# A change to a kernel

A Trainium2 kernel in raw Bass. Each change is traced through the code before it is run; then its result is given, and at the end why.

## The inputs

From the reference program:

~~~python
D_MODEL = 1024
BATCH = 1
SEQ = 2048
DEPTH = 1
DEC_BATCH = 1
DEC_SEQ = 32
PAST_LEN = 4096
CHUNK = 64
Q_BLOCK = 2 * CHUNK
HEAD_DIM = 64
D_R = D_MODEL // 2
D_F = D_MODEL - D_R
D_MIX = D_R + D_F
RWKV_HEADS = D_R // HEAD_DIM
FOX_HEADS = D_F // HEAD_DIM
DECAY_LORA = 64
A_LORA = 64
G_LORA = 128
RWKV_COLS = 3 * D_R + DECAY_LORA + A_LORA + G_LORA
FOX_COLS = 3 * D_F + FOX_HEADS + D_F
IN_COLS = RWKV_COLS + FOX_COLS
SHIFT = 2
N_EXPERTS = 32
N_GROUPS = 4
EXPERTS_PER_GROUP = N_EXPERTS // N_GROUPS
TOP_K = 2
D_EXPERT = D_MODEL // 2
MOE_BLOCK = 128
ALPHA = (2 * DEPTH) ** 0.25
BETA = (8 * DEPTH) ** -0.25
FORGET_BIAS = 3.0
LN_EPS = 1e-5
GN_EPS = 64e-5
QK_EPS = 1e-6
SCALE = HEAD_DIM ** -0.5
kernel_name = 'hybrid_rwkv7_fox_grouped_moe_stream_step'
~~~

The reference program's inputs, by name, type and shape:

~~~text
x_prompt: float32 [1, 2048, 1024]
x_sample: float32 [1, 32, 1024]
cache_fox_k: float32 [1, 1, 4096, 8, 64]
cache_fox_v: float32 [1, 1, 4096, 8, 64]
cache_fox_logf: float32 [1, 1, 4096, 8]
state_rwkv: float32 [1, 1, 8, 64, 64]
state_rwkv_shift: float32 [1, 1, 1, 1792]
w_in: float32 [1, 1024, 3848]
rwkv_mu: float32 [1, 1792]
rwkv_w0: float32 [1, 512]
rwkv_w2: float32 [1, 64, 512]
rwkv_a0: float32 [1, 512]
rwkv_a2: float32 [1, 64, 512]
rwkv_g2: float32 [1, 128, 512]
rwkv_k_k: float32 [1, 512]
rwkv_k_a: float32 [1, 512]
rwkv_r_k: float32 [1, 8, 64]
rwkv_lnx_w: float32 [1, 512]
rwkv_lnx_b: float32 [1, 512]
fox_b_f: float32 [1, 8]
fox_q_g: float32 [1, 64]
fox_k_g: float32 [1, 64]
w_out: float32 [1, 1024, 1024]
ln1_g: float32 [1, 1024]
ln1_b: float32 [1, 1024]
ln2_g: float32 [1, 1024]
ln2_b: float32 [1, 1024]
router_w: float32 [1024, 32]
router_b: float32 [32]
moe_w1: float32 [1, 32, 1024, 512]
moe_w3: float32 [1, 32, 1024, 512]
moe_w2: float32 [1, 32, 512, 1024]
~~~

## The kernel

This version passes the check below. Parts that the changes do not touch are left out, as marked.

~~~python
from contextlib import ExitStack
import concourse.bass as bass
from concourse import mybir
F32 = mybir.dt.float32
I32 = mybir.dt.int32
U32 = mybir.dt.uint32
ALU = mybir.AluOpType
ACT = mybir.ActivationFunctionType
AX_X = mybir.AxisListType.X
P = 128
D = 1024
KD = D // P
SEQ = 2048
NEW = 32
PAST = 4096
NT = SEQ // P
TILES = NT + 1
ROWS = TILES * P
HEADS = 8
DH = 64
DG = HEADS * DH
# ... lines 22 to 26 left out
EXPERTS = 32
GROUPS = 4
PER_GROUP = EXPERTS // GROUPS
DE = D // 2
TOKENS = SEQ + NEW
HALF_ROWS = P // 2
HALF_BLOCKS = (2 * TOKENS + EXPERTS * (HALF_ROWS - 1)) // HALF_ROWS
BLOCKS = HALF_BLOCKS // 2
ALPHA = 2.0 ** 0.25
LN_EPS = 1e-5
GN_EPS = 64e-5
QK_EPS = 1e-6
# ... lines 39 to 44 stand in the diff
        assert len(set(names)) == len(names)
    def begin(self, eng):
        eng.nop().then_inc(self.sem, self.ahead * len(self.names))
    def done(self, name):
        assert self.names[self.at % len(self.names)] == name, (self.names[self.at % len(self.names)], name)
        self.at += 1
        return self.sem, 1
    def after(self, name, t):
        return self.sem, (t + self.ahead) * len(self.names) + self.names.index(name) + 1
def hold(eng, sem):
    eng.sem_inc(sem, 1)
def begin_stores(eng, stored, per_tile=16):
# ... lines 57 to 60 left out
        for slot in (0, 1):
            tile(2 * j + slot, slot, j)
    tile(NT, 0, NT // 2, **last)
def constants(nc, ctx):
    keep = {}
    def sb(name, shape, dt=F32):
        keep[name] = ctx.enter_context(nc.sbuf_tensor(name, shape, dt))
        return keep[name]
    ready = ctx.enter_context(nc.semaphore("constants_ready"))
    keep["constants_ready"] = ready
    ident, ones, upto, before, after = (sb(n, [P, P]) for n in ("ident", "ones", "upto", "before", "after"))
    halves, causal = sb("halves", [P, P]), sb("causal", [P, P])
    sb("expert_id", [P, EXPERTS])
    sb("group_of", [P, EXPERTS])
    sb("expert", [P, TILES, 2])
    sb("logits", [P, TILES, EXPERTS])
    sb("gate", [P, TILES, 2])
    sb("rank", [P, TILES, 2])
    sb("counts", [P, EXPERTS])
    sb("row", [P, TILES, 2], I32)
    sb("frame_of", [P, BLOCKS], I32)
# ... lines 82 to 109 left out
            step(pool.tensor_copy(keep["expert_id"][:, :], ids[:, 0, :]))
            step(pool.tensor_copy(keep["group_of"][:, :], ids[:, 1, :]))
# ... lines 112 to 118 left out
def fox_projection(nc, io, keep):
    with ExitStack() as ctx:
        def sb(name, shape, dt=F32):
            return ctx.enter_context(nc.sbuf_tensor(name, shape, dt))
        def sem(name):
            return ctx.enter_context(nc.semaphore(name))
        psum = [ctx.enter_context(nc.psum_tensor(f"fp{b}", [P, 512], F32)) for b in range(8)]
        X, Q, K, V, G, S, T = psum[0:2], psum[2], psum[3], psum[4], psum[5], psum[6], psum[7]
# ... lines 127 to 129 left out
        bf = sb("f_bf", [P, HEADS])
# ... lines 131 to 161 left out
        block = ctx.enter_context(nc.Block())
# ... lines 163 to 206 left out
        def _(pool):
            pool.wait_ge(*xpe.after("xT1", NT - 2))
            pool.memset(x[:, 0, :], 0.0).then_inc(pool_ready, 1)
# ... lines 210 to 356 left out
        def sb(name, shape, dt=F32):
            return ctx.enter_context(nc.sbuf_tensor(name, shape, dt))
        def sem(name):
            semaphores.append(nc.alloc_semaphore(name=name))
            return semaphores[-1]
        PA, PB, CA, CB = (ctx.enter_context(nc.psum_tensor(f"rp_{n}", [P, 2, 512], F32)) for n in ("pa", "pb", "ca", "cb"))
        w = keep["w_rwkv"]
        w2 = sb("r_w2", [P, DG])
# ... lines 365 to 398 left out
        earlier = sb("r_earlier", [P, 2, C])
# ... lines 400 to 409 left out
        pool_held, held, pe_held = sem("r_pool_held"), sem("r_held"), sem("r_pe_held")
# ... lines 411 to 453 left out
        def eight(tile, at=0):
# ... lines 455 to 461 left out
        def over(ap, n=P):
            return ap.unsqueeze(2).broadcast_to([P, ap.shape[1], n])
        CROSSED = [(e, (e + turn) % 2, p) for turn in (0, 1) for p in range(PAIRS) for e in (0, 1)]
        block = ctx.enter_context(nc.Block())
# ... lines 466 to 561 left out
            def tile(t, slot, j, first=False, following=True):
                if isinstance(t, int) and t == NT - 2:
                    eng.wait_ge(*pre.after("xT1", NT - 2))
                    eng.memset(x[:, 0, :], 0.0).then_inc(pad_zeroed, 1)
                if following:
                    prepare(t + 1, 1 - slot, j + slot)
# ... lines 568 to 998 left out
            eng.tensor_tensor(eye[:, :], keep["ident"][:, 0:C], keep["ident"][:, C:P], ALU.add).then_inc(eye_made, 1)
            for c in (0, 1):
                h = half_of(c)
                eng.tensor_copy(earlier[h, 0, :], keep["before"][h, h])
                eng.tensor_copy(earlier[h, 1, :], keep["upto"][h, h])
                eng.tensor_copy(later[h, :], keep["after"][h, h])
# ... lines 1005 to 1045 left out
                    ins = eng.tensor_tensor_scan(out=cum[:, p, 1:P + 1], data0=keep["ones"][:, :], data1=ld[:, p, :],
                                                 initial=0.0, op0=ALU.mult, op1=ALU.add)
# ... lines 1048 to 1098 left out
                def row(m, n=C):
                    return m.unsqueeze(1).broadcast_to([P, HEADS, n])
# ... lines 1101 to 1239 left out
        def sb(name, shape, dt=F32):
            return ctx.enter_context(nc.sbuf_tensor(name, shape, dt))
        def sem(name):
            return ctx.enter_context(nc.semaphore(name))
# ... lines 1244 to 1250 left out
        score = [[ctx.enter_context(nc.psum_tensor(f"a_score{c}{e}", [P, 512], F32)) for e in (0, 1)] for c in (0, 1)]
        turned = [ctx.enter_context(nc.psum_tensor(f"a_turned{b}", [P, 512], F32)) for b in range(3)]
# ... lines 1253 to 1262 left out
        total = sb("a_total", [P, 4, 2, 4])
# ... lines 1264 to 1271 left out
        scored = sem("a_scored")
# ... lines 1273 to 1326 left out
        steps = list(schedule())
# ... lines 1328 to 1370 left out
        block = ctx.enter_context(nc.Block())
# ... lines 1372 to 1589 left out
        def sb(name, shape, dt=F32):
            return ctx.enter_context(nc.sbuf_tensor(name, shape, dt))
        def sem(name):
            return ctx.enter_context(nc.semaphore(name))
        turned = [ctx.enter_context(nc.psum_tensor(f"c_turned{a}", [P, 512], F32)) for a in range(PAIRS)]
        score = [[ctx.enter_context(nc.psum_tensor(f"c_score{s}{g}", [P, 512], F32)) for g in (0, 1)] for s in (0, 1)]
# ... lines 1596 to 1599 left out
        pick = sb("c_pick", [HEADS, 2, P])
# ... lines 1601 to 1609 left out
        total = sb("c_total", [P, 2, 4])
# ... lines 1611 to 1627 left out
        scored = sem("c_scored")
# ... lines 1629 to 1639 left out
        block = ctx.enter_context(nc.Block())
# ... lines 1641 to 1865 left out
def normalise(eng, dve, held, act_after, z, stats, mv, std, t):
    for half in (0, 1):
        ins = eng.bn_stats(stats[:, half, :], z[:, half * 512:(half + 1) * 512])
    ins.then_inc(*dve.done("stats"))
# ... lines 1870 to 1875 left out
    eng.reciprocal(mv[:, 3:4], std).then_inc(*dve.done("rstd"))
    eng.wait_ge(*dve.after("rstd", t))
    eng.tensor_scalar(z, z, mv[:, 0:1], mv[:, 3:4], ALU.subtract, ALU.mult).then_inc(*dve.done("norm"))
def mix(nc, io, keep):
    with ExitStack() as ctx:
        def sb(name, shape, dt=F32):
            return ctx.enter_context(nc.sbuf_tensor(name, shape, dt))
        def sem(name):
            return ctx.enter_context(nc.semaphore(name))
# ... lines 1885 to 1887 left out
        SC = ctx.enter_context(nc.psum_tensor("m_SC", [P, 512], F32))
# ... lines 1889 to 1896 left out
        z = sb("m_z", [P, D])
# ... lines 1898 to 1904 stand in the diff
        held = sem("m_held")
# ... lines 1906 to 1908 left out
        pe = Steps(sem("m_pe_steps"), ["hT0", "hT1", "score"])
        act = Steps(sem("m_act_steps"), ["std", "hT0", "hT1", "score"])
        dve = Steps(sem("m_dve_steps"), ["z0", "z1", "stats", "mv", "eps", "rstd", "norm", "gain", "out"])
# ... lines 1912 to 1921 stand in the diff
            begin_stores(sp, stored)
            def loads(t, slot, x_src, rows=P):
                sp.dma_start(ry[:, slot, :, :], io["ryT"][:, :, bass.ds(t * P, P)].rearrange("a p t -> p a t"))\
                  .then_inc(loaded[slot], 16)
                sp.dma_start(og[:, slot, :], io["og"][bass.ds(t * P, P), :]).then_inc(loaded[slot], 16)
                sp.dma_start(x[0:rows, slot, :], x_src).then_inc(loaded[slot], 16)
            def store(t, slot):
                sp.wait_ge(*dve.after("out", t))
                sp.dma_start(io["h"][bass.ds(t * P, P), :], h[:, slot, :]).then_inc(stored[slot], 16)
            loads(0, 0, io["x_prompt"][0, 0:P, :])
# ... lines 1932 to 1937 stand in the diff
                for slot in (0, 1):
# ... lines 1939 to 1950 left out
        def _(eng):
# ... lines 1952 to 1957 stand in the diff
        def _(eng):
            mpe.begin(eng)
            pe.begin(eng)
            ident = keep["ident"][:, :]
            def product(t, slot, turn):
# ... lines 1963 to 1979 left out
            def tile(t, slot, j):
                eng.wait_ge(*dve.after("out", t))
                for half in (0, 1):
                    eng.wait_ge(*act.after(f"hT{half}", t - 1))
                    for k in range(4):
                        c = 4 * half + k
                        mm = eng.transpose(HT[half][:, k * P:(k + 1) * P], h[:, slot, c * P:(c + 1) * P], ident)
# ... lines 1987 to 1995 stand in the diff
        @block.scalar
        def _(eng):
            mact.begin(eng)
            act.begin(eng)
            def product(t, slot, turn):
                eng.wait_ge(*mpe.after("fT", t))
                eng.wait_ge(*mpe.after("m", t - 1))
                eng.copy(fT[:, :, :], FT[:, :].rearrange("p (a t) -> p a t", a=PAIRS)).then_inc(*mact.done("fT"))
            def tile(t, slot, j):
                eng.wait_ge(*dve.after("eps", t))
                eng.activation(std[:, :], mv[:, 2:3], ACT.Sqrt).then_inc(*act.done("std"))
                for half in (0, 1):
                    eng.wait_ge(*pe.after(f"hT{half}", t))
                    eng.wait_ge(*pe.after("score", t - 1))
# ... lines 2010 to 2019 stand in the diff
            def product(t, slot, turn):
                eng.wait_ge(loaded[slot], 48 * (turn + 1))
                eng.wait_ge(*mpe.after("fT", t - 1))
                eng.tensor_tensor(f[:, :].unsqueeze(1), keep["fy"][:, bass.ds(t, 1), :], og[:, slot, :].unsqueeze(1),
                                  ALU.mult).then_inc(*mdve.done("f"))
            def tile(t, slot, j):
# ... lines 2026 to 2034 left out
                normalise(eng, dve, held, act.after("std", t), z[:, :], stats, mv, std[:, :], t)
                eng.wait_ge(*dve.after("norm", t))
# ... lines 2037 to 2148 stand in the diff
            return ctx.enter_context(nc.sbuf_tensor(name, shape, dt))
        def sem(name):
            return ctx.enter_context(nc.semaphore(name))
        frames = ctx.enter_context(nc.psum_tensor("d_frames", [P, 512], F32))
        ci = sb("d_ci", [P, EXPERTS], I32)
        nb = sb("d_nb", [P, EXPERTS])
        end, first = sb("d_end", [P, EXPERTS]), sb("d_first", [P, EXPERTS])
        N2 = 2 * TILES
        eq = sb("d_eq", [P, N2, EXPERTS])
        base = sb("d_base", [P, N2])
# ... lines 2159 to 2171 stand in the diff
            n = [0]
            def at(ins):
# ... lines 2174 to 2185 stand in the diff
            at(eng.tensor_tensor(eq[:, :, :], eq[:, :, :], first[:, :].unsqueeze(1).broadcast_to([P, N2, EXPERTS]),
                                 ALU.mult))
            at(eng.tensor_reduce(base[:, :], eq[:, :, :], AX_X, ALU.add))
            row = keep["row"][:, :, :].rearrange("p n i -> p (n i)")
# ... lines 2190 to 2196 left out
            for i, by in ((0, -float(BLOCKS)), (1, float(HALF_ROWS))):
                at(eng.scalar_tensor_tensor(out=partf[:, i, :], in0=second[:, :], scalar=by, in1=partf[:, i, :],
# ... lines 2199 to 2241 stand in the diff
            return ctx.enter_context(nc.sbuf_tensor(name, shape, dt))
        def sem(name):
            return ctx.enter_context(nc.semaphore(name))
        KE = DE // P
        XT = [ctx.enter_context(nc.psum_tensor(f"e_XT{b}", [P, 512], F32)) for b in range(2)]
        H1 = ctx.enter_context(nc.psum_tensor("e_H1", [P, 512], F32))
# ... lines 2248 to 2256 stand in the diff
        xT = sb("e_xT", [P, 2, KD, P])
        a = sb("e_a", [P, DE])
# ... lines 2259 to 2271 stand in the diff
        pe = Steps(sem("e_pe_steps"), ["h1", "h3"])
        act = Steps(sem("e_act_steps"), ["a"])
# ... lines 2274 to 2277 left out
        block = ctx.enter_context(nc.Block())
# ... lines 2279 to 2284 left out
        def over_blocks_ahead(eng, body, rest):
# ... lines 2286 to 2292 left out
            rest(BLOCKS - 1, 1, PAIRED - 1)
        def before(s, j):
# ... lines 2295 to 2315 stand in the diff
                    second_row(b + 1, "w1")
# ... lines 2317 to 2322 left out
            def ahead(b, s):
# ... lines 2324 to 2335 stand in the diff
                    ahead(2 * j + s + 2, s)
# ... lines 2337 to 2339 left out
        def _(eng):
            pool.begin(eng)
            def body(b, s, j):
                eng.wait_ge(*xpe.after("xT1", b - 2))
                hold(eng, held)
                eng.tensor_copy(idx[:, s:s + 1], keep["frame_of"][:, bass.ds(b, 1)]).then_inc(*pool.done("idx"))
                eng.wait_ge(*pool.after("idx", b))
                hold(eng, held)
                eng.indirect_dma_start(out=x[:, s, :], out_offset=None, in_=io["h"][:, :],
                                       in_offset=bass.IndirectOffsetOnAxis(ap=idx[:, s:s + 1], axis=0),
                                       bounds_check=ROWS - 1, oob_is_err=False).then_inc(x_loaded[s], 16)
            over_blocks(eng, body)
        @block.tensor
        def _(eng):
# ... lines 2354 to 2356 left out
            ident = keep["ident"][:, :]
# ... lines 2358 to 2366 left out
            def loaded(name, b, s, j):
                eng.wait_ge(first_loaded[name][s], 16 * (j + 1))
                eng.wait_ge(second_loaded[name], 16 * (b + 1))
            def product(name, b, s, j, place):
                w, out = {"h1": (w1, H1), "h3": (w3, H3)}[name]
                for k in range(KD):
                    on, off = k == 0, k == KD - 1
                    eng.matmul(out[lower, :], xT[:, s, k, lower], w[:, SECOND, k, :], start=on, stop=off)
                    mm = eng.matmul(out[upper, :], xT[:, s, k, upper], w[:, bass.ds(place, 1), k, :], start=on, stop=off)
                mm.then_inc(*pe.done(name))
# ... lines 2377 to 2475 left out
def combine(nc, io, keep):
    with ExitStack() as ctx:
        def sb(name, shape, dt=F32):
            return ctx.enter_context(nc.sbuf_tensor(name, shape, dt))
        def sem(name):
            return ctx.enter_context(nc.semaphore(name))
# ... lines 2482 to 2500 left out
        done = Steps(sem("z_done_steps"), ["gain", "out"])
        block = ctx.enter_context(nc.Block())
# ... lines 2503 to 2597 left out
        def _(eng):
            dve.begin(eng)
            done.begin(eng)
            eng.tensor_scalar(scaled[:, :], keep["ident"][:, :], ALPHA, None, ALU.mult).then_inc(scaled_made, 1)
# ... lines 2602 to 2610 left out
            for t in range(TILES):
                s, _ = turn(t)
                eng.wait_ge(*pe.after("sum", t))
                for half in (0, 1):
                    ins = eng.bn_stats(stats[:, s, half, :], Z[s][:, half * HALF:(half + 1) * HALF])
# ... lines 2616 to 2625 left out
def build(nc, io):
    with ExitStack() as ctx:
        keep = constants(nc, ctx)
        for name in ("w_rwkv", "w_out", "sample", "early_keys"):
            keep[name + "_loaded"] = ctx.enter_context(nc.semaphore(name + "_loaded"))
# ... lines 2631 to 2634 left out
        with ExitStack() as inner:
# ... lines 2636 to 2638 left out
            for name, shape in (("c_q", [P, PAIRS, NEW]), ("c_knew", [P, PAIRS, NEW]), ("c_negc", [HEADS, NEW]),
                                ("c_lf", [P, PAST // P, HEADS])):
                keep[name] = inner.enter_context(nc.sbuf_tensor(name, shape, F32))
# ... lines 2642 to 2650 stand in the diff
        'rwkv_lnx_w', 'rwkv_lnx_b', 'fox_b_f', 'fox_q_g', 'fox_k_g', 'w_out', 'ln1_g', 'ln1_b', 'ln2_g', 'ln2_b',
# ... lines 2652 to 2667 left out
    arrays, io = {}, {}
# ... lines 2669 to 2671 left out
        io[name] = nc.dram_tensor(f"in_{name}", a.shape, mybir.dt.from_np(a.dtype), kind="ExternalInput").ap()
    for name, shape, _ in _OUTS:
        io[name] = nc.dram_tensor(f"out_{name}", shape, F32, kind="ExternalOutput").ap()
    for name, shape, dt in _SCRATCH:
        io[name] = nc.dram_tensor(f"scratch_{name}", shape, dt, kind="Internal").ap()
# ... lines 2677 to 2679 left out
~~~

## The check

Each version is built for the chip and then run in the instruction-level simulator with its race detector on. The run must end, and the outputs must be finite and agree with the reference within bounds. A version can fail by a data race, a semaphore race, a deadlock, NaN or inf, wrong values, a read of memory that it has not written, or a refusal by the build. The simulator fills memory that was never written with NaN and refuses most reads of bytes that still belong to an earlier tile.

## Change 1, to the kernel above

~~~diff
--- before.py
+++ after.py
@@ -39,6 +39,7 @@
 SCALE = DH ** -0.5
 DECAY = 0.6065306597126334
 FAR = -1e30
+SECOND = 2
 class Steps:
     def __init__(self, sem, names, ahead=1):
         self.sem, self.names, self.ahead, self.at = sem, names, ahead, 0
@@ -1898,7 +1899,22 @@
         stats, mv, std = sb("m_stats", [P, 2, 6]), sb("m_mv", [P, 4]), sb("m_std", [P, 1])
         h = sb("m_h", [P, 2, D])
         hT = sb("m_hT", [P, KD, P])
+        rb = sb("t_rb", [P, EXPERTS])
+        score, sel, selm, gm, both, rank, base = (sb("t_" + n, [P, TILES, EXPERTS]) for n in (
+            "score", "sel", "selm", "gm", "both", "rank", "base"))
+        top = sb("t_top", [P, TILES, GROUPS, 8])
+        gs, gbest, ebest = (sb("t_" + n, [P, TILES, 8]) for n in ("gs", "gbest", "ebest"))
+        gidx, eidx = sb("t_gidx", [P, TILES, 8], U32), sb("t_eidx", [P, TILES, 8], U32)
+        gid, gsum, ginv = (sb("t_" + n, [P, TILES]) for n in ("gid", "gsum", "ginv"))
+        pick = sb("t_pick", [P, TILES, 2, EXPERTS])
+        prod = sb("t_prod", [P, TILES, 2, EXPERTS])
+        graw = sb("t_graw", [P, TILES, 2])
+        ROUTED = [(0, 4), (4, 8), (8, 12), (12, 15), (15, TILES)]
+        BEFORE, TOTAL = 4 * EXPERTS, 8 * EXPERTS
+        assert all(hi - lo <= 4 for lo, hi in ROUTED)
         weights_loaded = sem("m_weights_loaded")
+        bias_loaded, scored, padded, ranked = sem("t_bias_loaded"), sem("t_scored"), sem("t_padded"), sem("t_ranked")
+        steps, chosen, based, picked, counted = (sem("t_" + n) for n in ("steps", "chosen", "based", "picked", "counted"))
         loaded = [sem(f"m_loaded{s}") for s in (0, 1)]
         stored = [sem(f"m_stored{s}") for s in (0, 1)]
         rest_zeroed, rows_padded = sem("m_rest_zeroed"), sem("m_rows_padded")
@@ -1912,10 +1928,9 @@
         block = ctx.enter_context(nc.Block())
         def ahead_over_tiles(eng, product, tile):
             product(0, 0, 0)
-            with eng.Fori(0, NT // 2) as j:
-                for slot in (0, 1):
-                    product(2 * j + slot + 1, 1 - slot, j + slot)
-                    tile(2 * j + slot, slot, j)
+            for t in range(NT):
+                product(t + 1, (t + 1) % 2, (t + 1) // 2)
+                tile(t, t % 2, t // 2)
             tile(NT, 0, NT // 2)
         @block.sync
         def _(sp):
@@ -1932,6 +1947,7 @@
             loads(1, 1, io["x_prompt"][0, P:2 * P, :])
             with nc.allow_non_contiguous_dma(reason="small rows for all partitions"):
                 sp.dma_start(rw[:, :, :], io["router_w"].rearrange("(c p) n -> p c n", p=P)).then_inc(weights_loaded, 16)
+                sp.dma_start(rb[:, :], io["router_b"].unsqueeze(0).broadcast_to([P, EXPERTS])).then_inc(bias_loaded, 16)
                 sp.dma_start(gain[:, :], io["ln1_g"].broadcast_to([P, D])).then_inc(weights_loaded, 16)
                 sp.dma_start(offset[:, :], io["ln1_b"].broadcast_to([P, D])).then_inc(weights_loaded, 16)
             with sp.Fori(0, NT // 2 - 1) as j:
@@ -1952,6 +1968,8 @@
             eng.memset(keep["fy"][NEW:2 * NEW, NT, :], 0.0).then_inc(rest_zeroed, 1)
             eng.memset(keep["fy"][DH:P, NT, :], 0.0).then_inc(rest_zeroed, 1)
             eng.wait_ge(rest_zeroed, 2)
+            eng.memset(gs[:, :, :], FAR).then_inc(padded, 1)
+            eng.wait_ge(padded, 1)
             eng.wait_ge(*dve.after("z1", NT - 2))
             eng.memset(x[:, 0, :], 0.0).then_inc(rows_padded, 1)
         @block.tensor
@@ -1987,9 +2005,26 @@
                     mm.then_inc(*pe.done(f"hT{half}"))
                 eng.wait_ge(*act.after("hT1", t))
                 eng.wait_ge(*act.after("score", t - 1))
+                for n, (lo, hi) in enumerate(ROUTED):
+                    if t == hi + 2:
+                        eng.wait_ge(counted, n + 1)
                 for c in range(KD):
                     mm = eng.matmul(SC[:, 0:EXPERTS], hT[:, c, :], rw[:, c, :], start=(c == 0), stop=(c == KD - 1))
                 mm.then_inc(*pe.done("score"))
+                for n, (lo, hi) in enumerate(ROUTED):
+                    if t == min(hi + 1, NT):
+                        ranks(n, lo, hi)
+            def ranks(n, lo, hi):
+                eng.wait_ge(picked, n + 1)
+                if n:
+                    eng.wait_ge(counted, n)
+                for rows, a, z in ((P, lo, min(hi, NT)), (NEW, max(lo, NT), hi)):
+                    if a < z:
+                        at, m = (a - lo) * EXPERTS, (z - a) * EXPERTS
+                        rhs = both[0:rows, a:z, :].rearrange("p t e -> p (t e)")
+                        eng.matmul(SC[:, BEFORE + at:BEFORE + at + m], keep["before"][0:rows, :], rhs, start=True, stop=True)
+                        mm = eng.matmul(SC[:, TOTAL + at:TOTAL + at + m], keep["ones"][0:rows, :], rhs, start=True, stop=True)
+                mm.then_inc(ranked, 1)
             eng.wait_ge(keep["w_out_loaded"], 16)
             eng.wait_ge(weights_loaded, 48)
             ahead_over_tiles(eng, product, tile)
@@ -2010,10 +2045,89 @@
                     eng.copy(hT[:, 4 * half:4 * half + 4, :], HT[half][:, :].rearrange("p (a t) -> p a t", a=4))\
                        .then_inc(*act.done(f"hT{half}"))
                 eng.wait_ge(*pe.after("score", t))
-                eng.copy(keep["logits"][:, bass.ds(t, 1), :], SC[:, 0:EXPERTS].unsqueeze(1)).then_inc(*act.done("score"))
+                eng.copy(keep["logits"][:, t, :], SC[:, 0:EXPERTS]).then_inc(*act.done("score"))
+                for lo, hi in ROUTED:
+                    if t == hi - 1:
+                        eng.wait_ge(*act.after("score", t))
+                        eng.activation(score[:, lo:hi, :], keep["logits"][:, lo:hi, :], ACT.Sigmoid).then_inc(scored, 1)
             ahead_over_tiles(eng, product, tile)
         @block.vector
         def _(eng):
+            count_of = [0]
+            def at(ins):
+                count_of[0] += 1
+                ins.then_inc(steps, 1)
+                eng.wait_ge(steps, count_of[0])
+            def choose(n, lo, hi):
+                m = hi - lo
+                def over(ap, rest):
+                    return ap.unsqueeze(2).broadcast_to([P, m, rest])
+                def row(ap):
+                    return ap.unsqueeze(1).broadcast_to([P, m, EXPERTS])
+                def maxima(done, values, best, index):
+                    for t in range(lo, hi):
+                        eng.max(out=best[:, t, :], in_=values[:, t, :]).then_inc(chosen, 1)
+                    eng.wait_ge(chosen, done + m)
+                    for t in range(lo, hi):
+                        eng.max_index(out=index[:, t, :], in_max=best[:, t, :], in_values=values[:, t, :])\
+                           .then_inc(chosen, 1)
+                    eng.wait_ge(chosen, done + 2 * m)
+                g = slice(lo, hi)
+                eng.wait_ge(scored, n + 1)
+                if n == 0:
+                    eng.wait_ge(bias_loaded, 16)
+                    eng.wait_ge(padded, 1)
+                at(eng.tensor_tensor(sel[:, g, :], score[:, g, :], row(rb[:, :]), ALU.add))
+                for t in range(lo, hi):
+                    for k in range(GROUPS):
+                        ins = eng.max(out=top[:, t, k, :], in_=sel[:, t, k * PER_GROUP:(k + 1) * PER_GROUP])
+                    ins.then_inc(chosen, 1)
+                eng.wait_ge(chosen, 5 * lo + m)
+                at(eng.tensor_tensor(gs[:, g, 0:GROUPS].unsqueeze(3), top[:, g, :, 0:1], top[:, g, :, 1:2], ALU.add))
+                maxima(5 * lo + m, gs, gbest, gidx)
+                at(eng.tensor_copy(gid[:, g], gidx[:, g, 0:1].rearrange("p t o -> p (t o)")))
+                at(eng.tensor_tensor(gm[:, g, :], row(keep["group_of"][:, :]), over(gid[:, g], EXPERTS), ALU.is_equal))
+                at(eng.tensor_scalar(selm[:, g, :], gm[:, g, :], -FAR, FAR, ALU.mult, ALU.add))
+                at(eng.tensor_tensor(gm[:, g, :], gm[:, g, :], sel[:, g, :], ALU.mult))
+                at(eng.tensor_tensor(selm[:, g, :], selm[:, g, :], gm[:, g, :], ALU.add))
+                maxima(5 * lo + 3 * m, selm, ebest, eidx)
+                at(eng.tensor_copy(keep["expert"][:, g, :], eidx[:, g, 0:2]))
+                for i in (0, 1):
+                    at(eng.tensor_tensor(pick[:, g, i, :], row(keep["expert_id"][:, :]),
+                                         keep["expert"][:, g, i:i + 1].broadcast_to([P, m, EXPERTS]), ALU.is_equal))
+                eng.tensor_tensor(both[:, g, :], pick[:, g, 0, :], pick[:, g, 1, :], ALU.add).then_inc(picked, 1)
+                for i in (0, 1):
+                    at(eng.tensor_tensor(prod[:, g, i, :], pick[:, g, i, :], score[:, g, :], ALU.mult))
+                at(eng.tensor_reduce(graw[:, g, :], prod[:, g, :, :], AX_X, ALU.add))
+                at(eng.tensor_tensor(gsum[:, g].unsqueeze(2), graw[:, g, 0:1], graw[:, g, 1:2], ALU.add))
+                at(eng.reciprocal(ginv[:, g], gsum[:, g]))
+                at(eng.tensor_tensor(keep["gate"][:, g, :], graw[:, g, :], over(ginv[:, g], 2), ALU.mult))
+            def count(n, lo, hi):
+                g, m = slice(lo, hi), (hi - lo) * EXPERTS
+                eng.wait_ge(ranked, n + 1)
+                eng.wait_ge(*act.after("score", min(hi + 1, NT)))
+                for t in range(lo, hi):
+                    eng.wait_ge(based, t + 1)
+                    before_t = SC[:, TOTAL + (t - lo) * EXPERTS:TOTAL + (t - lo + 1) * EXPERTS]
+                    after_t = base[:, t + 1, :] if t < NT else keep["counts"][:, :]
+                    eng.tensor_tensor(after_t, base[:, t, :], before_t, ALU.add).then_inc(based, 1)
+                eng.wait_ge(based, hi + 1)
+                eng.tensor_tensor(rank[:, g, :].rearrange("p t e -> p (t e)"), SC[:, BEFORE:BEFORE + m],
+                                  base[:, g, :].rearrange("p t e -> p (t e)"), ALU.add).then_inc(counted, 1)
+                eng.wait_ge(counted, n + 1)
+                for i in (0, 1):
+                    at(eng.tensor_tensor(prod[:, g, i, :], pick[:, g, i, :], rank[:, g, :], ALU.mult))
+                at(eng.tensor_reduce(keep["rank"][:, g, :], prod[:, g, :, :], AX_X, ALU.add))
+            def route_behind(t):
+                for n, (lo, hi) in enumerate(ROUTED):
+                    if hi < TILES and t == hi + 1:
+                        count(n, lo, hi)
+                for n, (lo, hi) in enumerate(ROUTED):
+                    if t == min(hi, NT):
+                        choose(n, lo, hi)
+                if t == NT:
+                    count(len(ROUTED) - 1, *ROUTED[-1])
+            eng.memset(base[:, 0, :], 0.0).then_inc(based, 1)
             mdve.begin(eng)
             dve.begin(eng)
             eng.wait_ge(rest_zeroed, 2)
@@ -2037,112 +2151,28 @@
                 eng.tensor_tensor(z[:, :], z[:, :], gain[:, :], ALU.mult).then_inc(*dve.done("gain"))
                 eng.wait_ge(*dve.after("gain", t))
                 eng.tensor_tensor(h[:, slot, :], z[:, :], offset[:, :], ALU.add).then_inc(*dve.done("out"))
+                route_behind(t)
             eng.wait_ge(weights_loaded, 48)
             ahead_over_tiles(eng, product, tile)
-def route(nc, io, keep):
-    with ExitStack() as ctx:
-        def sb(name, shape, dt=F32):
-            return ctx.enter_context(nc.sbuf_tensor(name, shape, dt))
-        def sem(name):
-            return ctx.enter_context(nc.semaphore(name))
-        before = [ctx.enter_context(nc.psum_tensor(f"t_before{s}", [P, 512], F32)) for s in (0, 1)]
-        total = [ctx.enter_context(nc.psum_tensor(f"t_total{s}", [P, 512], F32)) for s in (0, 1)]
-        rb = sb("t_rb", [P, EXPERTS])
-        score, sel, selm, gm, both, rank, base = (sb("t_" + n, [P, TILES, EXPERTS]) for n in (
-            "score", "sel", "selm", "gm", "both", "rank", "base"))
-        top = sb("t_top", [P, TILES, GROUPS, 8])
-        gs, gbest, ebest = (sb("t_" + n, [P, TILES, 8]) for n in ("gs", "gbest", "ebest"))
-        gidx, eidx = sb("t_gidx", [P, TILES, 8], U32), sb("t_eidx", [P, TILES, 8], U32)
-        gid, gsum, ginv = (sb("t_" + n, [P, TILES]) for n in ("gid", "gsum", "ginv"))
-        pick = sb("t_pick", [P, TILES, 2, EXPERTS])
-        prod = sb("t_prod", [P, TILES, 2, EXPERTS])
-        graw = sb("t_graw", [P, TILES, 2])
-        bias_loaded, scored, padded, ranked = sem("t_bias_loaded"), sem("t_scored"), sem("t_padded"), sem("t_ranked")
-        steps = sem("t_steps")
-        chosen = sem("t_chosen")
-        counted = sem("t_counted")
-        picked = sem("t_picked")
-        block = ctx.enter_context(nc.Block())
-        @block.sync
-        def _(sp):
-            with nc.allow_non_contiguous_dma(reason="one row for all partitions"):
-                sp.dma_start(rb[:, :], io["router_b"].unsqueeze(0).broadcast_to([P, EXPERTS])).then_inc(bias_loaded, 16)
-        @block.gpsimd
-        def _(eng):
-            eng.memset(gs[:, :, :], FAR).then_inc(padded, 1)
-        @block.scalar
-        def _(eng):
-            eng.activation(score[:, :, :], keep["logits"][:, :, :], ACT.Sigmoid).then_inc(scored, 1)
-        @block.tensor
-        def _(eng):
-            eng.wait_ge(picked, 1)
-            cols = NT * EXPERTS
-            for s, (rows, tiles) in enumerate(((P, slice(0, NT)), (NEW, slice(NT, TILES)))):
-                n = (tiles.stop - tiles.start) * EXPERTS
-                rhs = both[0:rows, tiles, :].rearrange("p t e -> p (t e)")
-                eng.matmul(before[s][:, 0:n], keep["before"][0:rows, :], rhs, start=True, stop=True)
-                eng.matmul(total[s][:, 0:n], keep["ones"][0:rows, :], rhs, start=True, stop=True).then_inc(ranked, 1)
-        @block.vector
-        def _(eng):
-            n = [0]
-            def at(ins):
-                n[0] += 1
-                ins.then_inc(steps, 1)
-                eng.wait_ge(steps, n[0])
-            def over(ap, rest):
-                return ap.unsqueeze(2).broadcast_to([P, TILES, rest])
-            def row(ap):
-                return ap.unsqueeze(1).broadcast_to([P, TILES, EXPERTS])
-            def maxima(done, values, best, index):
-                for t in range(TILES):
-                    eng.max(out=best[:, t, :], in_=values[:, t, :]).then_inc(chosen, 1)
-                eng.wait_ge(chosen, done + TILES)
-                for t in range(TILES):
-                    eng.max_index(out=index[:, t, :], in_max=best[:, t, :], in_values=values[:, t, :])\
-                       .then_inc(chosen, 1)
-                eng.wait_ge(chosen, done + 2 * TILES)
-            eng.wait_ge(scored, 1)
-            eng.wait_ge(bias_loaded, 16)
-            at(eng.tensor_tensor(sel[:, :, :], score[:, :, :], row(rb[:, :]), ALU.add))
-            for t in range(TILES):
-                for g in range(GROUPS):
-                    ins = eng.max(out=top[:, t, g, :], in_=sel[:, t, g * PER_GROUP:(g + 1) * PER_GROUP])
-                ins.then_inc(chosen, 1)
-            eng.wait_ge(chosen, TILES)
-            eng.wait_ge(padded, 1)
-            at(eng.tensor_tensor(gs[:, :, 0:GROUPS].unsqueeze(3), top[:, :, :, 0:1], top[:, :, :, 1:2], ALU.add))
-            maxima(TILES, gs, gbest, gidx)
-            at(eng.tensor_copy(gid[:, :], gidx[:, :, 0:1].rearrange("p t o -> p (t o)")))
-            at(eng.tensor_tensor(gm[:, :, :], row(keep["group_of"][:, :]), over(gid[:, :], EXPERTS), ALU.is_equal))
-            at(eng.tensor_scalar(selm[:, :, :], gm[:, :, :], -FAR, FAR, ALU.mult, ALU.add))
-            at(eng.tensor_tensor(gm[:, :, :], gm[:, :, :], sel[:, :, :], ALU.mult))
-            at(eng.tensor_tensor(selm[:, :, :], selm[:, :, :], gm[:, :, :], ALU.add))
-            maxima(3 * TILES, selm, ebest, eidx)
-            at(eng.tensor_copy(keep["expert"][:, :, :], eidx[:, :, 0:2]))
-            for i in (0, 1):
-                at(eng.tensor_tensor(pick[:, :, i, :], row(keep["expert_id"][:, :]),
-                                     keep["expert"][:, :, i:i + 1].broadcast_to([P, TILES, EXPERTS]), ALU.is_equal))
-            eng.tensor_tensor(both[:, :, :], pick[:, :, 0, :], pick[:, :, 1, :], ALU.add).then_inc(picked, 1)
-            for i in (0, 1):
-                at(eng.tensor_tensor(prod[:, :, i, :], pick[:, :, i, :], score[:, :, :], ALU.mult))
-            at(eng.tensor_reduce(graw[:, :, :], prod[:, :, :, :], AX_X, ALU.add))
-            at(eng.tensor_tensor(gsum[:, :].unsqueeze(2), graw[:, :, 0:1], graw[:, :, 1:2], ALU.add))
-            at(eng.reciprocal(ginv[:, :], gsum[:, :]))
-            at(eng.tensor_tensor(keep["gate"][:, :, :], graw[:, :, :], over(ginv[:, :], 2), ALU.mult))
-            eng.wait_ge(ranked, 2)
-            eng.memset(base[:, 0, :], 0.0).then_inc(counted, 1)
-            for t in range(NT):
-                eng.wait_ge(counted, t + 1)
-                eng.tensor_tensor(base[:, t + 1, :], base[:, t, :], total[0][:, t * EXPERTS:(t + 1) * EXPERTS],
-                                  ALU.add).then_inc(counted, 1)
-            eng.wait_ge(counted, TILES)
-            at(eng.tensor_tensor(keep["counts"][:, :], base[:, NT, :], total[1][:, 0:EXPERTS], ALU.add))
-            at(eng.tensor_tensor(rank[:, 0:NT, :].rearrange("p t e -> p (t e)"), before[0][:, :],
-                                 base[:, 0:NT, :].rearrange("p t e -> p (t e)"), ALU.add))
-            at(eng.tensor_tensor(rank[:, NT, :], before[1][:, 0:EXPERTS], base[:, NT, :], ALU.add))
-            for i in (0, 1):
-                at(eng.tensor_tensor(prod[:, :, i, :], pick[:, :, i, :], rank[:, :, :], ALU.mult))
-            at(eng.tensor_reduce(keep["rank"][:, :, :], prod[:, :, :, :], AX_X, ALU.add))
+def expert_loads(sp, io, keep):
+    tiles_of, held = keep["e_weights"], keep["e_sp_held"]
+    first_loaded, second_loaded = keep["e_first_loaded"], keep["e_second_loaded"]
+    def weights(name, e):
+        return io["moe_" + name][0, bass.ds(e, 1)].rearrange("o (p k) n -> p o k n", p=P)
+    def first_row(b, s, *names):
+        e = sp.value_load(keep["block_expert"][0:1, bass.ds(b, 1)], min_val=0, max_val=EXPERTS - 1)
+        place = sp.value_load(keep["block_place"][0:1, bass.ds(b, 1)], min_val=0, max_val=1)
+        fresh = sp.value_load(keep["block_fresh"][0:1, bass.ds(b, 1)], min_val=0, max_val=1)
+        for name in names:
+            sp.dma_start(tiles_of[name][:, bass.ds(place, 1), :, :], weights(name, e), cond=fresh)\
+              .then_inc(first_loaded[name][s], 16)
+    def second_row(b, name):
+        hold(sp, held)
+        e = sp.value_load(keep["block_expert"][0:1, bass.ds(b + BLOCKS, 1)], min_val=0, max_val=EXPERTS - 1)
+        fresh = sp.value_load(keep["block_fresh"][0:1, bass.ds(b + BLOCKS, 1)], min_val=0, max_val=1)
+        sp.dma_start(tiles_of[name][:, SECOND:SECOND + 1, :, :], weights(name, e), cond=fresh)\
+          .then_inc(second_loaded[name], 16)
+    return first_row, second_row
 def dispatch(nc, io, keep):
     with ExitStack() as ctx:
         def sb(name, shape, dt=F32):
@@ -2159,13 +2189,20 @@
         part = sb("d_part", [P, 2, N2], I32)
         partf = sb("d_partf", [P, 2, N2])
         second = sb("d_second", [P, N2])
-        cmp = sb("d_cmp", [1, HALF_BLOCKS, EXPERTS])
+        col_i, col, be_col = sb("d_col_i", [P, 1], I32), sb("d_col", [P, 1]), sb("d_be_col", [P, 1])
+        cmp = sb("d_cmp", [P, EXPERTS])
         be, bf, fresh = (sb("d_" + n, [1, HALF_BLOCKS]) for n in ("be", "bf", "fresh"))
+        turned = sb("d_turned", [BLOCKS, P])
+        blocks_row = ctx.enter_context(nc.psum_tensor("d_blocks_row", [P, 512], F32))
+        frames_back = ctx.enter_context(nc.psum_tensor("d_frames_back", [P, 512], F32))
         count_i, count = sb("d_count_i", [P, P], I32), sb("d_count", [P, P])
         frame_i, frame = sb("d_frame_i", [P, N2], I32), sb("d_frame", [P, N2])
         in_block = sb("d_in_block", [P, N2, BLOCKS])
         in_row = sb("d_in_row", [P, N2, P])
         numbered, steps, marked, placed = sem("d_numbered"), sem("d_steps"), sem("d_marked"), sem("d_placed")
+        ends_known, blocks_turned, blocks_known = sem("d_ends_known"), sem("d_blocks_turned"), sem("d_blocks_known")
+        frames_copied, frames_turned = sem("d_frames_copied"), sem("d_frames_turned")
+        PIECES = [(0, 9), (9, 18), (18, 27), (27, N2)]
         block = ctx.enter_context(nc.Block())
         @block.vector
         def _(eng):
@@ -2174,12 +2211,31 @@
                 n[0] += 1
                 ins.then_inc(steps, 1)
                 eng.wait_ge(steps, n[0])
+            eng.wait_ge(numbered, 3)
+            at(eng.tensor_copy(count[:, :], count_i[:, :]))
+            at(eng.tensor_copy(frame[:, :], frame_i[:, :]))
+            at(eng.tensor_copy(col[:, :], col_i[:, :]))
             at(eng.tensor_scalar(ci[:, :], keep["counts"][:, :], float(HALF_ROWS - 1), None, ALU.add))
             at(eng.tensor_scalar(ci[:, :], ci[:, :], 6, None, ALU.arith_shift_right))
             at(eng.tensor_copy(nb[:, :], ci[:, :]))
             at(eng.tensor_tensor_scan(out=end[:, :], data0=keep["ones"][:, 0:EXPERTS], data1=nb[:, :], initial=0.0,
                                       op0=ALU.mult, op1=ALU.add))
+            at(eng.tensor_tensor(cmp[:, :], end[:, :], col[:, :].broadcast_to([P, EXPERTS]), ALU.is_le))
+            at(eng.tensor_reduce(be_col[:, :], cmp[:, :], AX_X, ALU.add))
+            eng.tensor_scalar(be_col[:, :], be_col[:, :], float(EXPERTS - 1), None, ALU.min).then_inc(ends_known, 1)
             at(eng.tensor_tensor(first[:, :], end[:, :], nb[:, :], ALU.subtract))
+            eng.wait_ge(blocks_turned, 1)
+            at(eng.tensor_copy(be[:, :], blocks_row[0:1, 0:HALF_BLOCKS]))
+            at(eng.tensor_copy(keep["block_expert"][:, :], be[:, :]))
+            at(eng.tensor_tensor(fresh[:, 1:HALF_BLOCKS], be[:, 1:HALF_BLOCKS], be[:, 0:HALF_BLOCKS - 1], ALU.not_equal))
+            for i in (0, BLOCKS):
+                at(eng.memset(fresh[:, i:i + 1], 1.0))
+            at(eng.tensor_copy(keep["block_fresh"][:, :], fresh[:, :]))
+            at(eng.tensor_tensor_scan(out=bf[:, :], data0=keep["ones"][0:1, 0:HALF_BLOCKS], data1=fresh[:, :], initial=0.0,
+                                      op0=ALU.mult, op1=ALU.add))
+            at(eng.tensor_copy(keep["block_place"][:, :], bf[:, :]))
+            eng.tensor_scalar(keep["block_place"][:, :], keep["block_place"][:, :], 1, None, ALU.bitwise_and)\
+               .then_inc(blocks_known, 1)
             at(eng.tensor_tensor(eq[:, :, :], keep["expert_id"][:, :].unsqueeze(1).broadcast_to([P, N2, EXPERTS]),
                                  keep["expert"][:, :, :].rearrange("p n i -> p (n i)").unsqueeze(2)
                                  .broadcast_to([P, N2, EXPERTS]), ALU.is_equal))
@@ -2199,43 +2255,48 @@
                                             op0=ALU.mult, op1=ALU.add))
             at(eng.scalar_tensor_tensor(out=row, in0=partf[:, 0, :], scalar=float(P), in1=partf[:, 1, :],
                                         op0=ALU.mult, op1=ALU.add))
-            eng.wait_ge(numbered, 2)
-            at(eng.tensor_copy(count[:, :], count_i[:, :]))
-            at(eng.tensor_copy(frame[:, :], frame_i[:, :]))
-            at(eng.tensor_tensor(in_row[:, :, :], count[:, :].unsqueeze(1).broadcast_to([P, N2, P]),
-                                 partf[:, 1, :].unsqueeze(2).broadcast_to([P, N2, P]), ALU.is_equal))
             at(eng.tensor_tensor(in_block[:, :, :], count[:, 0:BLOCKS].unsqueeze(1).broadcast_to([P, N2, BLOCKS]),
                                  partf[:, 0, :].unsqueeze(2).broadcast_to([P, N2, BLOCKS]), ALU.is_equal))
-            eng.tensor_tensor(in_block[:, :, :], in_block[:, :, :], frame[:, :].unsqueeze(2)
-                              .broadcast_to([P, N2, BLOCKS]), ALU.mult).then_inc(marked, 1)
-            at(eng.tensor_tensor(cmp[:, :, :], end[0:1, :].unsqueeze(1).broadcast_to([1, HALF_BLOCKS, EXPERTS]),
-                                 count[0:1, 0:HALF_BLOCKS].unsqueeze(2).broadcast_to([1, HALF_BLOCKS, EXPERTS]), ALU.is_le))
-            at(eng.tensor_reduce(be[:, :], cmp[:, :, :], AX_X, ALU.add))
-            at(eng.tensor_scalar(be[:, :], be[:, :], float(EXPERTS - 1), None, ALU.min))
-            at(eng.tensor_copy(keep["block_expert"][:, :], be[:, :]))
-            at(eng.tensor_tensor(fresh[:, 1:HALF_BLOCKS], be[:, 1:HALF_BLOCKS], be[:, 0:HALF_BLOCKS - 1], ALU.not_equal))
-            for i in (0, BLOCKS):
-                at(eng.memset(fresh[:, i:i + 1], 1.0))
-            at(eng.tensor_copy(keep["block_fresh"][:, :], fresh[:, :]))
-            at(eng.tensor_tensor_scan(out=bf[:, :], data0=keep["ones"][0:1, 0:HALF_BLOCKS], data1=fresh[:, :], initial=0.0,
-                                      op0=ALU.mult, op1=ALU.add))
-            at(eng.tensor_copy(keep["block_place"][:, :], bf[:, :]))
-            at(eng.tensor_scalar(keep["block_place"][:, :], keep["block_place"][:, :], 1, None, ALU.bitwise_and))
+            at(eng.tensor_tensor(in_block[:, :, :], in_block[:, :, :], frame[:, :].unsqueeze(2)
+                                 .broadcast_to([P, N2, BLOCKS]), ALU.mult))
+            for a, b in PIECES:
+                eng.tensor_tensor(in_row[:, a:b, :], count[:, :].unsqueeze(1).broadcast_to([P, b - a, P]),
+                                  partf[:, 1, a:b].unsqueeze(2).broadcast_to([P, b - a, P]), ALU.is_equal).then_inc(marked, 1)
             eng.wait_ge(placed, 1)
-            at(eng.tensor_copy(keep["frame_of"][:, :], frames[:, 0:BLOCKS]))
+            eng.tensor_copy(turned[:, :], frames[0:BLOCKS, 0:P]).then_inc(frames_copied, 1)
+            eng.wait_ge(frames_turned, 1)
+            at(eng.tensor_copy(keep["frame_of"][:, :], frames_back[:, 0:BLOCKS]))
+        @block.sync
+        def _(sp):
+            first_row, second_row = expert_loads(sp, io, keep)
+            sp.wait_ge(blocks_known, 1)
+            hold(sp, keep["e_sp_held"])
+            first_row(0, 0, "w1")
+            second_row(0, "w1")
+            first_row(0, 0, "w3")
+            second_row(0, "w3")
+            first_row(1, 1, "w1", "w3")
+            first_row(0, 0, "w2")
         @block.tensor
         def _(eng):
-            eng.wait_ge(marked, 1)
-            for n in range(N2):
-                rows = P if n < 2 * NT else NEW
-                mm = eng.matmul(frames[:, 0:BLOCKS], in_row[0:rows, n, :], in_block[0:rows, n, :],
-                                start=(n == 0), stop=(n == N2 - 1))
+            eng.wait_ge(ends_known, 1)
+            eng.matmul(blocks_row[0:1, 0:P], be_col[:, :], keep["ident"][:, :], start=True, stop=True).then_inc(blocks_turned, 1)
+            for n, (a, b) in enumerate(PIECES):
+                eng.wait_ge(marked, n + 1)
+                for m in range(a, b):
+                    rows = P if m < 2 * NT else NEW
+                    mm = eng.matmul(frames[0:BLOCKS, 0:P], in_block[0:rows, m, :], in_row[0:rows, m, :],
+                                    start=(m == 0), stop=(m == N2 - 1))
             mm.then_inc(placed, 1)
+            eng.wait_ge(frames_copied, 1)
+            eng.transpose(frames_back[:, 0:BLOCKS], turned[:, :], keep["ident"][0:BLOCKS, 0:BLOCKS]).then_inc(frames_turned, 1)
         @block.gpsimd
         def _(eng):
             eng.iota(count_i[:, :], pattern=[[1, P]], base=0, channel_multiplier=0).then_inc(numbered, 1)
             eng.wait_ge(numbered, 1)
             eng.iota(frame_i[:, :], pattern=[[P, TILES], [0, 2]], base=0, channel_multiplier=1).then_inc(numbered, 1)
+            eng.wait_ge(numbered, 2)
+            eng.iota(col_i[:, :], pattern=[[0, 1]], base=0, channel_multiplier=1).then_inc(numbered, 1)
 def experts(nc, io, keep):
     with ExitStack() as ctx:
         def sb(name, shape, dt=F32):
@@ -2248,9 +2309,7 @@
         H3 = ctx.enter_context(nc.psum_tensor("e_H3", [P, 512], F32))
         GT = ctx.enter_context(nc.psum_tensor("e_GT", [P, 512], F32))
         Y = [ctx.enter_context(nc.psum_tensor(f"e_Y{b}", [P, 512], F32)) for b in range(2)]
-        w1, w3 = sb("e_w1", [P, 3, KD, DE]), sb("e_w3", [P, 3, KD, DE])
-        w2 = sb("e_w2", [P, 3, KE, D])
-        SECOND = 2
+        w1, w3, w2 = (keep["e_weights"][n] for n in ("w1", "w3", "w2"))
         upper, lower = slice(0, HALF_ROWS), slice(HALF_ROWS, P)
         idx = sb("e_idx", [P, 2], I32)
         x = sb("e_x", [P, 2, D])
@@ -2259,13 +2318,11 @@
         g = sb("e_g", [P, DE])
         gT = sb("e_gT", [P, KE, P])
         y = sb("e_y", [P, 2, D])
-        first_loaded = {n: [sem(f"e_{n}_first_loaded{s}") for s in (0, 1)] for n in ("w1", "w3", "w2")}
-        second_loaded = {n: sem(f"e_{n}_second_loaded") for n in ("w1", "w3", "w2")}
-        tiles_of = {"w1": w1, "w3": w3, "w2": w2}
+        first_loaded, second_loaded = keep["e_first_loaded"], keep["e_second_loaded"]
         pool = Steps(sem("e_pool_steps"), ["idx"])
         x_loaded = [sem(f"e_x_loaded{s}") for s in (0, 1)]
         stored = [sem(f"e_stored{s}") for s in (0, 1)]
-        held, sp_held = sem("e_pool_held"), sem("e_sp_held")
+        held, sp_held = sem("e_pool_held"), keep["e_sp_held"]
         xpe = Steps(sem("e_x_pe_steps"), ["xT0", "xT1"], ahead=2)
         xact = Steps(sem("e_x_act_steps"), ["xT0"])
         xdve = Steps(sem("e_x_dve_steps"), ["xT1"])
@@ -2295,21 +2352,7 @@
             return (1 - s, j - 1 + s)
         @block.sync
         def _(sp):
-            def weights(name, e):
-                return io["moe_" + name][0, bass.ds(e, 1)].rearrange("o (p k) n -> p o k n", p=P)
-            def first_row(b, s, *names):
-                e = sp.value_load(keep["block_expert"][0:1, bass.ds(b, 1)], min_val=0, max_val=EXPERTS - 1)
-                place = sp.value_load(keep["block_place"][0:1, bass.ds(b, 1)], min_val=0, max_val=1)
-                fresh = sp.value_load(keep["block_fresh"][0:1, bass.ds(b, 1)], min_val=0, max_val=1)
-                for name in names:
-                    sp.dma_start(tiles_of[name][:, bass.ds(place, 1), :, :], weights(name, e), cond=fresh)\
-                      .then_inc(first_loaded[name][s], 16)
-            def second_row(b, name):
-                hold(sp, sp_held)
-                e = sp.value_load(keep["block_expert"][0:1, bass.ds(b + BLOCKS, 1)], min_val=0, max_val=EXPERTS - 1)
-                fresh = sp.value_load(keep["block_fresh"][0:1, bass.ds(b + BLOCKS, 1)], min_val=0, max_val=1)
-                sp.dma_start(tiles_of[name][:, SECOND:SECOND + 1, :, :], weights(name, e), cond=fresh)\
-                  .then_inc(second_loaded[name], 16)
+            first_row, second_row = expert_loads(sp, io, keep)
             def body(b, s, last=False):
                 if not last:
                     sp.wait_ge(*pe.after("h1", b))
@@ -2324,12 +2367,6 @@
                 sp.wait_ge(*pe.after("h3", b - 2))
                 hold(sp, sp_held)
                 first_row(b, s, "w1", "w3")
-            first_row(0, 0, "w1")
-            second_row(0, "w1")
-            first_row(0, 0, "w3")
-            second_row(0, "w3")
-            first_row(1, 1, "w1", "w3")
-            first_row(0, 0, "w2")
             with sp.Fori(0, PAIRED - 1) as j:
                 for s in (0, 1):
                     body(2 * j + s, s)
@@ -2642,9 +2679,15 @@
             fox_prompt(nc, io, keep)
             fox_sample(nc, io, keep)
             mix(nc, io, keep)
-        route(nc, io, keep)
-        dispatch(nc, io, keep)
-        experts(nc, io, keep)
+        with ExitStack() as inner:
+            keep["e_weights"] = {name: inner.enter_context(nc.sbuf_tensor(f"e_{name}", shape, F32))
+                                 for name, shape in (("w1", [P, 3, KD, DE]), ("w3", [P, 3, KD, DE]), ("w2", [P, 3, DE // P, D]))}
+            keep["e_first_loaded"] = {n: [inner.enter_context(nc.semaphore(f"e_{n}_first_loaded{s}")) for s in (0, 1)]
+                                      for n in ("w1", "w3", "w2")}
+            keep["e_second_loaded"] = {n: inner.enter_context(nc.semaphore(f"e_{n}_second_loaded")) for n in ("w1", "w3", "w2")}
+            keep["e_sp_held"] = inner.enter_context(nc.semaphore("e_sp_held"))
+            dispatch(nc, io, keep)
+            experts(nc, io, keep)
         combine(nc, io, keep)
 _INS = ['x_prompt', 'x_sample', 'cache_fox_k', 'cache_fox_v', 'cache_fox_logf', 'state_rwkv', 'state_rwkv_shift',
         'w_in', 'rwkv_mu', 'rwkv_w0', 'rwkv_w2', 'rwkv_a0', 'rwkv_a2', 'rwkv_g2', 'rwkv_k_k', 'rwkv_k_a', 'rwkv_r_k',
~~~

### Trace

1. The hunks, in order.
- `SECOND = 2` becomes a module constant.
- `mix` takes the routing buffers, `ROUTED`, `BEFORE = 128`, `TOTAL = 256`, and nine semaphores.
- `ahead_over_tiles` becomes a Python loop.
- Sync loads `rb` on `bias_loaded`; GpSimd sets `gs` on `padded`.
- PE gains a wait on `counted` and `ranks`, writing bank `SC`.
- Scalar gains a Sigmoid per group on `scored`.
- Vector gains `choose`, `count`, `route_behind` and `memset(base[:, 0, :])`.
- `route` is removed; `expert_loads` is factored out.
- `dispatch`: new SBUF buffers, PSUM `blocks_row` and `frames_back`, five semaphores, `PIECES`, a sync block, swapped matmul operands, a transpose, a third iota.
- `experts` takes weights and semaphores from `keep`; its first six loads move to `dispatch`.
- `build` allocates these.

2. Placement per tile, NT = 16, TILES = 17. Sigmoid for group n comes at t = hi-1: 3, 7, 11, 14, 16. `choose` comes at min(hi, 16): 4, 8, 12, 15, 16. `ranks` comes at min(hi+1, 16): 5, 9, 13, 16 (n=3), 16 (n=4). `count` comes at hi+1: 5, 9, 13, 16, and n=4 after `choose(4)` at 16. The PE wait `counted >= n+1` sits at t = hi+2: 6, 10, 14; for n = 3, 4 the values 17 and 19 never occur.

3. Does the cycle around t = 5 close? PE `ranks(0)` needs `picked >= 1`, given by `choose(0)` after Vector tile 4, which needs `scored >= 1` from Scalar tile 3. `count(0)` after Vector `out` 5 waits `ranked >= 1` and `act.after("score", 5)`; Scalar needs only std 5, PE hT 5 and score 5, all of which hang on `out` 5. Scalar and PE run `product(6)` before tile 5; it needs Vector's `f` of 6, issued before Vector tile 5. The loads of tile 6 need the slot of tile 4 free, also earlier. Groups 1 and 2 repeat this four tiles later.

4. The last tile. Vector order: `count(3)`, `choose(4)`, `count(4)`. PE order: score 16, `ranks(3)` (`picked >= 4` from t = 15, `counted >= 3` from t = 13), `ranks(4)` (`picked >= 5`, `counted >= 4`). `count(3)` takes `ranked >= 4` and score 16 and gives `counted = 4`. `choose(4)` needs `scored >= 5`, issued by Scalar right after score 16. Then `ranked = 5` frees `count(4)`. The chain ends.

5. Bank `SC` now has three users. The Trainium skill, page "PSUM — Partial Sum Buffer", says two engines on one bank and quadrant at once collide even at disjoint columns. The pairs:
- Vector reads in `count(0)` against Scalar's copy at t = 5: closed by `act.after("score", min(hi + 1, NT))`.
- Vector reads against PE score 6: closed by `counted >= 1`. Its incrementing instruction is the last `SC` read and follows `wait_ge(based, hi + 1)`, which covers the earlier ones.
- Scalar's copy at t = 6 follows PE score 6, so it follows those reads.
- PE `ranks(0)` writes against Scalar's copy at t = 5. PE issues `mm.then_inc(*pe.done("score"))` and then `ranks(0)`, whose sole wait is `picked >= 1`. Scalar waits `pe.after("score", 5)` and reads `SC[:, 0:32]`. Is `picked` ordered after that copy? It is raised in Vector tile 4, before `out` 5, so it is already met when PE reaches score 5. The reverse order is also absent: Scalar never waits on `ranked`. PE writes columns 128:256 and 256:384 on all 128 partitions while Scalar reads columns 0:32 of the same bank. The wait `act.after("score", t - 1)` covers only copy 4. Nothing orders the pair.
- At t = 9, `ranks(1)` adds `counted >= 1`, which covers copy 5, not copy 9. At t = 13 and for `ranks(3)` at t = 16 the same gap stands. `ranks(4)` is covered: `counted >= 4` follows `act.after("score", 16)`.

6. Written bits. `start=True` in `ranks` clears the bits of the whole bank but keeps the data. The score group is complete by then, since the same PSUM page states matmuls start and complete in program order, and the next group opens with `start=(c == 0)`. Every `ranks` matmul has its own `start=True`, so no sum is lost. For n = 4: rows 128 at offset 0 (tile 15), rows 32 at offset 32 (tile 16); the highest column is 384, inside 512.

7. Vector counters. `chosen` gains 5 per tile: group 1 starts at 20 = 5·4, waits 24, then 28 and 32, then 36 and 40 = 5·8. `based` is 1 after the memset; tile t waits t+1 and raises it to t+2; the final wait hi+1 is 5 for group 0 and 18 for group 4, where t = 16 writes `keep["counts"]`. Groups touch disjoint slices of `score`, `both` and `pick`; the reuse of `prod[:, g]` in `count` follows the `at` on `graw`. Sigmoid waits `act.after("score", t)` for its own `logits`. `gs` and `rb` are awaited at n = 0.

8. The Python loop gives `product` slot (t+1)%2 and turn (t+1)//2: for t = 0, 1, 15 that is (1,0), (0,1), (0,8), equal to the old `1 - slot`, `j + slot`. Lines that depend on `t` being an int are partly left out.

9. `dispatch`, Vector and GpSimd. `numbered >= 3` precedes the three copies. `be_col[p]` counts the experts with `end <= p`, capped at 31. HALF_BLOCKS = (4160 + 2016)//64 = 96, BLOCKS = 48, so 128 partitions suffice. The matmul with `be_col` [128,1] against `ident` yields the row [1,128], read after `blocks_turned`. `be_col` is final at `ends_known`.

10. The frames. lhsT `in_block` [rows,48] and rhs `in_row` [rows,128] give [48,128]; `marked >= 1` follows the `at` on `in_block`. PIECES cover 0 to 34. The chain `placed`, `frames_copied`, `frames_turned` orders the matmuls, copy, transpose to [128,48] and last copy, in separate banks; three banks are used.

11. Moved weight loads. They follow `blocks_known`, raised by the last write to `block_place`, with earlier writes behind `at`. The semaphores live across both blocks, so `16 * (j + 1)` and `16 * (b + 1)` keep their meaning. Space in `dispatch`: weights 3 × 49152 = 144 KiB, `in_row` 17 KiB, `in_block` 6.4 KiB, `eq` 4.3 KiB, small ones about 4 KiB, near 176 KiB plus `keep`. The rest of `keep` and of `mix` (growth about 28 KiB) is in lines left out, so no total can be formed.

12. Weighing. The counters agree, no cycle appears, and the `dispatch` rewrite is ordered. The fault is in step 5: the `ranks` matmuls write bank `SC` unordered against Scalar's read of that bank in the same tile, first at t = 5, on every schedule. The bytes are disjoint, so values would stay right in simulation and the failure rests on the bank conflict being reported. A space refusal in `mix` or `dispatch` would come earlier but is not shown by the printed lines. The forecast is a PSUM bank conflict.

Verdict before the run: it fails with a data race (chance of passing: 24 in 100).

### Result

The version failed with a data race.

~~~text
PsumBankConflict: PSUM bank conflict (core 0): Activation READ(m_SC) and the earlier PE WRITE(m_SC) both use PSUM bank 7, partitions 0-31, and nothing orders them: the earlier instruction is PE instruction #13189 and engine Activation is only synchronized with PE instructions through #13187.
Prior Instruction I-24436 :  PE Matmult out=[dt.float32@m_SC_set+256:[[512, 128], [1, 128]]] in=[dt.float32@t_both_set:[[544, 128], [1, 128]], dt.float32@ones_set:[[128, 128], [1, 128]]] start_tensor_calc=True stop_tensor_calc=True tile_size=(128, 128) tile_position=(0, 0)  update:S[t_ranked]++1
Current Instruction I-25015 : ACT TensorCopy wait:S[m_pe_steps]>=21 out=[dt.float32@logits_set+160:[[544, 128], [1, 32]]] in=[dt.float32@m_SC_set:[[512, 128], [1, 32]]]  update:S[m_act_steps]++1
~~~

## Trying a fix

Step 5 found this fault. The earlier PE write is the `TOTAL` matmul of `ranks(0)`, at m_SC+256, updating `t_ranked`; the Activation read is copy 5, at logits+160 = 5·32, waiting for `m_pe_steps` 21 = 6·3+3. `ranks` must wait for its tile's copy, at every group.

~~~diff
--- before.py
+++ after.py
@@ -2017,4 +2017,5 @@
             def ranks(n, lo, hi):
                 eng.wait_ge(picked, n + 1)
+                eng.wait_ge(*act.after("score", min(hi + 1, NT)))
                 if n:
                     eng.wait_ge(counted, n)
~~~

The wait is for copy 5, 9, 13 or 16, so each `ranks` write follows Scalar's read of `SC`. No cycle: that copy needs only score of the same tile, issued before `ranks`. The next `std` hangs on Vector after `count`, which waits for the same copy, so the count is not overtaken. No space is added. What remains is a fault hidden in later tiles or in `dispatch`, such as the weight loads moved ahead. Chance of passing: 77 in 100.

The patched version passed the check.

The run confirms the added wait; no chip ran the patched version. It cures the fault by ordering the accesses, and gives up the overlap of the `ranks` matmuls with the copy. "at every group" is too wide: `ranks(4)` was already covered by `counted >= 4`. The wait could also stand before the call in `tile`.

## Why change 1 failed

The rule comes from the message and agrees with the Trainium skill, page "PSUM — Partial Sum Buffer": two engines may not use one bank and quadrant without an order between them, even at disjoint columns. Before the change only the score matmuls wrote `SC` in the printed code, and `act.after("score", t - 1)` kept them behind the previous copy.

A chip would be harmed where the two overlap: by that page, the collision raises `PSUM_COLLISION`, the run ends with status 1004, and the reader mostly gets wrong data, here logits (not run).

The trace in hindsight. Step 5 decided it, naming the reported pair. Three details are false, and none touches the verdict. Step 1 says that six loads move to `dispatch`; the six calls issue seven loads, because `first_row(1, 1, "w1", "w3")` issues two. Step 3 says std 5 hangs on `out` 5, but it waits on `dve.after("eps", t)` and comes before `out` 5; only hT 5 and score 5 wait for `out` 5. Step 6 gives 384 in its sentence on n = 4, whose columns end at 256 + 64 = 320; 384 is the end for the groups of four tiles.

The same gap named at t = 9, 13 and 16 is not in the message; the added wait covers those tiles, so the patched version lacks it. The trace named no separate second fault.

Step 3 (loads of tile 6) and step 8 rested partly on left-out lines, and step 11 formed no space total. The first result settles the space doubt, since the build accepted the kernel. The patched version, which differs by one wait, settles the counters and `dispatch` in the simulator. Step 12's "values would stay right in simulation" was not tested alone.

To carry over. When a change puts new matmul outputs into spare columns of a PSUM bank that ScalarE or VectorE already reads, check that each new matmul is ordered against that engine's access of the same trip wherever both use one bank and quadrant. The order may run either way, and it may come through another wait, as `counted >= 4` gave it to `ranks(4)`. A wait for the previous trip's access, or on a semaphore raised before the access, does not by itself order the pair.
